# A change to a kernel

A Trainium2 kernel in Tile. Each change is traced through the code before it is run; then its result is given, and at the end why.

## The inputs

From the reference program:

~~~python
D_MODEL = 1024
BATCH = 1
SEQ = 256
DEPTH = 1
F32 = jnp.float32
MEM_LEN = 256
DIFF_HEADS = 8
DIFF_HEAD_DIM = 64
DIFF_V_DIM = 2 * DIFF_HEAD_DIM
ROPE_THETA = 500000.0
ROT_DIM = DIFF_HEAD_DIM // 4
Q_BLOCK = 128
GDN_HEADS = 8
GDN_HEAD_DIM = 128
CONV_WIDTH = 4
CHUNK = 64
MEM_HEADS = 4
MEM_HEAD_DIM = D_MODEL // MEM_HEADS
N_EXPERTS = 32
TOP_K = 4
EXPERT_FF = D_MODEL
SWIGLU_LIMIT = 7.0
SWIGLU_ALPHA = 1.702
EXPERT_BLOCK = 128
DEEPNORM_ALPHA = (2 * DEPTH) ** 0.25
DEEPNORM_BETA = (8 * DEPTH) ** -0.25
DIFF_QK_W = DIFF_HEADS * 2 * DIFF_HEAD_DIM
DIFF_V_W = DIFF_HEADS * DIFF_V_DIM
GDN_W = GDN_HEADS * GDN_HEAD_DIM
IN_SPLITS = (DIFF_QK_W, DIFF_QK_W, DIFF_V_W, GDN_W, GDN_W, GDN_W, GDN_W,
             GDN_HEADS, GDN_HEADS, D_MODEL, D_MODEL)
IN_PROJ_W = 3 * DIFF_QK_W + 4 * GDN_W + 2 * GDN_HEADS + 2 * D_MODEL
kernel_name = "hybrid_diffattn_gdn_moe_deepnorm"
~~~

The reference program's inputs, by name, type and shape:

~~~text
x: float32 [1, 256, 1024]
mem: float32 [1, 256, 1024]
positions: int32 [1, 256]
w_in: float32 [1, 1024, 9232]
diff_lambda_q1: float32 [1, 64]
diff_lambda_k1: float32 [1, 64]
diff_lambda_q2: float32 [1, 64]
diff_lambda_k2: float32 [1, 64]
diff_subln_g: float32 [1, 128]
w_diff_o: float32 [1, 1024, 1024]
gdn_conv_w: float32 [1, 4, 3072]
gdn_A_log: float32 [1, 8]
gdn_dt_bias: float32 [1, 8]
gdn_norm_g: float32 [1, 128]
w_gdn_o: float32 [1, 1024, 1024]
w_mix_o: float32 [1, 1024, 1024]
ln1_g: float32 [1, 1024]
ln1_b: float32 [1, 1024]
w_cq: float32 [1, 1024, 1024]
w_ck: float32 [1, 1024, 1024]
w_cv: float32 [1, 1024, 1024]
w_co: float32 [1, 1024, 1024]
ln2_g: float32 [1, 1024]
ln2_b: float32 [1, 1024]
w_router: float32 [1, 1024, 32]
b_router: float32 [1, 32]
w_exp_in: float32 [1, 32, 1024, 2048]
b_exp_in: float32 [1, 32, 2048]
w_exp_out: float32 [1, 32, 1024, 1024]
b_exp_out: float32 [1, 32, 1024]
ln3_g: float32 [1, 1024]
ln3_b: float32 [1, 1024]
~~~

## The kernel

This version passes the check below. Parts that the changes do not touch are left out, as marked.

~~~python
import math
from contextlib import ExitStack
import numpy as np
import concourse.bacc as bacc
import concourse.bass as bass
import concourse.tile as tile
from concourse import mybir
from concourse.bass_utils import run_bass_kernel_spmd
from concourse.masks import make_identity
from concourse._compat import with_exitstack
F32 = mybir.dt.float32
F32R = mybir.dt.float32r
BF16 = mybir.dt.bfloat16
I32 = mybir.dt.int32
U32 = mybir.dt.uint32
AF = mybir.ActivationFunctionType
OP = mybir.AluOpType
AX = mybir.AxisListType
P = 128
D = 1024
T = 256
NT = T // P
KT = D // P
E = 32
CAP = 64
HD = 8
NB = (2, 3, 3)
ALPHA = 2.0 ** 0.25
LAMBDA_INIT = 0.8 - 0.6 * math.exp(0.0)
NEG = -1.0e30
ROPE_THETA = 500000.0
ROT = 16
DQ, DK, DV, GQ, GK, GV, GZ, GB, GA, GTA, GTB = (
    0, 1024, 2048, 3072, 4096, 5120, 6144, 7168, 7176, 7184, 8208)
@with_exitstack
def layer_kernel(ctx, tc, a, out, dbg=None):
    nc = tc.nc
    dbg = dbg or {}
    def probe(name, src):
        if name in dbg:
            nc.sync.dma_start(dbg[name], src)
    PSUM = bass.MemoryType.PSUM
    left, right = ExitStack(), ExitStack()
    def pool(stack, name, bufs=1, side="left"):
        return stack.enter_context(tc.tile_pool(name=name, bufs=bufs, side=side, reuse_waits="tile"))
    stP = ExitStack()
    pg = stP.enter_context(tc.tile_pool(name="pg", bufs=NB[0], space=PSUM))
    pj = stP.enter_context(tc.tile_pool(name="pj", bufs=NB[1], space=PSUM))
    pp = stP.enter_context(tc.tile_pool(name="pp", bufs=NB[2], space=PSUM))
    keep = pool(ctx, "keep")
    ring = pool(ctx, "ring", bufs=3)
    def gbank(name):
        return pg.tile([P, 512], F32, tag="pg", name=name)
    def jbank(name):
        return pj.tile([P, 512], F32, tag="pj", name=name)
    def bank(name):
        return pp.tile([P, 512], F32, tag="pp", name=name)
    def v4(ps):
        return ps.rearrange("p (u c) -> p u c", u=4)
    def v2(ps, n=2):
        return ps.rearrange("p (u c) -> p u c", u=2)
    stW = ExitStack()
    wk = pool(stW, "wk", side="right")
    tp = pool(stW, "tp", bufs=2, side="right")
    hl = pool(stW, "hl", bufs=2, side="right")
    stA = ExitStack()
    A0 = pool(stA, "A0")
    w_in = a["w_in"]
    def wchunk(view, name):
        w = ring.tile([P, 8, 512], F32, tag="ring", name=name)
        nc.sync.dma_start(w, view)
        return w
    def sq(name, half):
        return a[name][0].rearrange("(k p) n -> p k n", p=P)[:, :, half * 512:half * 512 + 512]
    def split_load(dst, src, name):
        h, l = dst
        view = src.rearrange("(k p) t -> p k t", p=P)
        for q in range(4):
            raw = tp.tile([P, 2, T], F32, tag="u", name=f"{name}raw{q}")
            ks = slice(2 * q, 2 * q + 2)
            nc.sync.dma_start(raw, view[:, ks, :])
            nc.scalar.activation(h[:, ks, :], raw, AF.Copy)
            nc.vector.tensor_tensor(l[:, ks, :], raw, h[:, ks, :], op=OP.subtract)
    def hl_tile(p, tag, name):
        t = p.tile([P, 2, 8, T], F32R, tag=tag, name=name)
        return t[:, 0], t[:, 1]
    xT = hl_tile(A0, "xT", "xT")
    split_load(xT, a["xT"], "xT")
    w_abr = wk.tile([P, KT, 16], F32, name="w_abr")
    nc.gpsimd.dma_start(w_abr, a["w_ab"])
    convw = wk.tile([P, 24, 4], F32, name="convw")
    nc.gpsimd.dma_start(convw, a["conv_wT"].rearrange("p (b w) -> p b w", w=4))
    alog = wk.tile([P, HD], F32, name="alog")
    nc.gpsimd.dma_start(alog, a["gdn_A_log"].to_broadcast([P, HD]))
    dtb = wk.tile([P, HD], F32, name="dtb")
    nc.gpsimd.dma_start(dtb, a["gdn_dt_bias"].to_broadcast([P, HD]))
    posi = wk.tile([P, NT], I32, name="posi")
    nc.gpsimd.dma_start(posi, a["positions"].rearrange("o (t p) -> p (o t)", p=P))
    lamv = wk.tile([P, 4, 64], F32, name="lamv")
    for i, nm in enumerate(("diff_lambda_q1", "diff_lambda_k1", "diff_lambda_q2", "diff_lambda_k2")):
        nc.gpsimd.dma_start(lamv[:, i, :], a[nm].to_broadcast([P, 64]))
    gng = wk.tile([P, 1], F32, name="gng")
    nc.gpsimd.dma_start(gng, a["gdn_norm_g"].rearrange("o p -> p o"))
    slg = wk.tile([P, 1], F32, name="slg")
    nc.gpsimd.dma_start(slg, a["diff_subln_g"].rearrange("o p -> p o"))
    ident = keep.tile([P, P], F32, name="ident")
    make_identity(nc, ident)
    iota_s = keep.tile([P, T], F32, name="iota_s")
    nc.gpsimd.iota(iota_s, pattern=[[1, T]], base=0, channel_multiplier=0,
                   allow_small_or_imprecise_dtypes=True)
    Gt = keep.tile([P, NT, E], F32, name="Gt")
    posm = keep.tile([P, NT, E], F32, name="posm")
    cnt_i = keep.tile([1, E], I32, name="cnt_i")
    identb = wk.tile([P, P], BF16, name="identb")
    nc.vector.tensor_copy(identb, ident)
    ones = wk.tile([P, P], F32, name="ones")
    nc.vector.memset(ones, 1.0)
    rmc = wk.tile([P, P], F32, name="rmc")
    nc.gpsimd.iota(rmc, pattern=[[1, P]], base=0, channel_multiplier=-1,
                   allow_small_or_imprecise_dtypes=True)
    upper = wk.tile([P, P], F32, name="upper")
    nc.vector.tensor_scalar(upper, rmc, 0.0, None, op0=OP.is_ge)
    iota_e = wk.tile([P, E], F32, name="iota_e")
    nc.gpsimd.iota(iota_e, pattern=[[1, E]], base=0, channel_multiplier=0,
                   allow_small_or_imprecise_dtypes=True)
    def rsqrt(p, v, n, tag, steps=3):
        h = p.tile([P, n], I32, tag=tag + "h", name=tag + "h")
        nc.vector.tensor_scalar(h, v.bitcast(I32), 1, None, op0=OP.arith_shift_right)
        s = p.tile([P, n], I32, tag=tag + "s", name=tag + "s")
        nc.vector.tensor_scalar(s, h, -1.0, float(0x5F3759DF), op0=OP.mult, op1=OP.add)
        y = s.bitcast(F32)
        t = p.tile([P, n], F32, tag=tag + "t", name=tag + "t")
        r = p.tile([P, n], F32, tag=tag + "r", name=tag + "r")
        for _ in range(steps):
# ... lines 135 to 139 left out
    def addmask(name, cond, fill):
        f = tp.tile([P, P], F32, tag="same", name=name + "f")
        nc.vector.tensor_scalar(f, rmc, 0.0, fill, op0=cond, op1=OP.mult)
        b = wk.tile([P, P], BF16, name=name)
        nc.vector.tensor_copy(b, f)
        return b
# ... lines 146 to 148 left out
    pidx = wk.tile([P, 1], I32, name="pidx")
    nc.gpsimd.iota(pidx, pattern=[[0, 1]], base=0, channel_multiplier=1)
    fidx = tp.tile([P, P], I32, tag="u", name="fidx")
    nc.gpsimd.iota(fidx, pattern=[[1, P]], base=0, channel_multiplier=0)
    pf = wk.tile([P, 1], F32, name="pf")
    pi2 = wk.tile([P, 1], I32, name="pi2")
    LV = [1, 2, 4, 8, 16, 32, 64]
    MT = {}
    prev = None
    for s in LV + [128]:
        sh = int(math.log2(s))
        fi2 = tp.tile([P, P], I32, tag="th", name=f"fi2_{s}")
# ... lines 161 to 163 left out
        b = tp.tile([P, P], F32, tag="same", name=f"same{s}")
        nc.vector.tensor_copy(b, fi2)
        nc.vector.tensor_scalar(b, b, pf, None, op0=OP.is_equal)
        if s > 1:
            m = wk.tile([P, P], F32, name=f"MT{s // 2}")
            nc.vector.tensor_tensor(m, b, prev, op=OP.subtract)
            if s == 2:
                M1 = wk.tile([P, P], F32, name="M1")
# ... lines 172 to 177 left out
    lprod = tp.tile([P, 2, 64], F32, tag="th", name="lprod")
    nc.vector.tensor_tensor(lprod[:, 0, :], lamv[:, 0, :], lamv[:, 1, :], op=OP.mult)
    nc.vector.tensor_tensor(lprod[:, 1, :], lamv[:, 2, :], lamv[:, 3, :], op=OP.mult)
    lsum = wk.tile([P, 2], F32, name="lsum")
    nc.vector.tensor_reduce(lsum, lprod, axis=AX.X, op=OP.add)
    nc.scalar.activation(lsum, lsum, AF.Exp)
    nlam = wk.tile([P, 1], F32, name="nlam")
# ... lines 185 to 188 left out
    posf = wk.tile([P, NT], F32, name="posf")
    nc.vector.tensor_copy(posf, posi)
    invf = np.power(np.float32(ROPE_THETA), -np.arange(0, ROT, 2, dtype=np.float32) / np.float32(ROT))
    ang = wk.tile([P, NT, 8], F32, name="ang")
    for i in range(8):
        nc.vector.tensor_scalar(ang[:, :, i], posf, float(invf[i]), None, op0=OP.mult)
    rr = wk.tile([P, NT, 8], F32, name="rr")
    rn = wk.tile([P, NT, 8], F32, name="rn")
    MAGIC = 12582912.0
    TWO_PI = 2.0 * math.pi
# ... lines 199 to 209 left out
    PI_LO = 3.1415925
    nc.vector.tensor_scalar(rr, rr, PI_LO, -PI_LO, op0=OP.min, op1=OP.max)
    nc.vector.tensor_scalar(rn, rn, PI_LO, -PI_LO, op0=OP.min, op1=OP.max)
    sin = wk.tile([P, NT, 8], F32, name="sin")
    cos = wk.tile([P, NT, 8], F32, name="cos")
    nc.scalar.activation(sin, rr, AF.Sin)
    nc.scalar.activation(cos, rn, AF.Sin)
    def split(raw, shape, name):
        h = hl.tile(shape, F32R, tag="wh", name=name + "h")
        l = hl.tile(shape, F32R, tag="wl", name=name + "l")
        nc.scalar.activation(h, raw, AF.Copy)
        nc.vector.tensor_tensor(l, raw, h, op=OP.subtract)
        return h, l
    def proj_fm(ps, src, w, cb, name):
        h, l = split(w[:, :, cb * P:(cb + 1) * P], [P, KT, P], f"{name}{cb}")
        for k in range(KT):
            nc.tensor.matmul(ps, h[:, k, :], src[0][:, k, :], start=k == 0, stop=False)
            nc.tensor.matmul(ps, h[:, k, :], src[1][:, k, :], start=False, stop=False)
            nc.tensor.matmul(ps, l[:, k, :], src[0][:, k, :], start=False, stop=k == KT - 1)
# ... lines 229 to 242 left out
    beta = wk.tile([P, NT, HD], F32, name="beta")
    gdec = wk.tile([P, NT, HD], F32, name="gdec")
    ab = wk.tile([P, NT, 16], F32, name="ab")
    w_ab = wk.tile([P, 2, KT, 16], F32R, tag="w_ab", name="w_ab")
# ... lines 247 to 251 left out
        sl = ps_ab[:, t * 16:t * 16 + 16]
# ... lines 253 to 260 left out
    spx = wk.tile([P, NT, HD], F32, name="spx")
    spa = wk.tile([P, NT, HD], F32, name="spa")
    spu = wk.tile([P, NT, HD], F32, name="spu")
# ... lines 264 to 281 left out
    Gc = wk.tile([P, NT, HD], F32, name="Gc")
    Gn = wk.tile([P, NT, HD], F32, name="Gn")
    eG = wk.tile([P, NT, HD], F32, name="eG")
    eGl = wk.tile([P, NT, HD], F32, name="eGl")
# ... lines 286 to 295 left out
    gp = pool(stA1, "gp", bufs=1)
    def split_evac(dst, hs, ts, ps, scale, name):
        h, l = dst[0][:, hs, ts], dst[1][:, hs, ts]
        nc.scalar.activation(h, ps, AF.Copy, scale=scale)
        nc.vector.scalar_tensor_tensor(l, ps, scale, h, op0=OP.mult, op1=OP.subtract)
    def bmask(m):
        return m[:, None, :].to_broadcast([P, 4, P])
    units = [(hl_, c) for hl_ in range(2) for c in range(2)]
    def gdn_proj(g):
        res = []
        ws = [wchunk(w_in[2 * g], f"w_g{g}0"), wchunk(w_in[2 * g + 1], f"w_g{g}1")]
        for i in range(3):
            dst = gp.tile([P, 2, T], F32, tag="qkv"[i] + "T", bufs=2, name=f"{'qkv'[i]}T{g}")
            u = tp.tile([P, 2, T], F32, tag="u", name=f"u{g}{i}")
# ... lines 310 to 319 left out
            th = tp.tile([P, 2, T], F32, tag="th", name=f"th{g}{i}")
# ... lines 321 to 323 left out
        zs = gp.tile([P, NT, 2 * P], F32, tag="zs", bufs=2, name=f"zs{g}")
# ... lines 325 to 330 left out
    def gdn_chain(g, QT, KTt, VT, zs):
        H = [2 * g, 2 * g + 1]
        Hs = slice(2 * g, 2 * g + 2)
        ps_n = gbank(f"ps_n{g}")
        for i, src in enumerate((QT, KTt)):
            s2 = tp.tile([P, 2, T], F32, tag="th", name=f"s2_{i}{g}")
# ... lines 337 to 342 left out
        ss = gp.tile([P, 2, NT, 2], F32, tag="ss", name=f"ss{g}")
# ... lines 344 to 347 left out
        bk = gp.tile([P, NT, 2], F32, tag="bk", name=f"bk{g}")
        nc.vector.tensor_tensor(bk, beta[:, :, Hs], rk, op=OP.mult)
        bk2 = gp.tile([P, NT, 2], F32, tag="bk2", name=f"bk2{g}")
        nc.vector.tensor_tensor(bk2, bk, rk, op=OP.mult)
        nbkg = gp.tile([P, 2], F32, tag="nbkg", name=f"nbkg{g}")
# ... lines 353 to 359 left out
        qkT = gp.tile([P, 4, P], F32, tag="qkT", name=f"qkT{g}")
# ... lines 361 to 369 left out
        L = gp.tile([P, 4, P], F32, tag="L", name=f"L{g}")
# ... lines 371 to 380 left out
        Tm = gp.tile([P, 4, P], F32, tag="Tm", name=f"Tm{g}")
        R = gp.tile([P, 4, P], F32, tag="R", name=f"R{g}")
        ps = gbank(f"ps_lt{g}")
        for u in range(4):
            nc.tensor.transpose(ps[:, u * P:(u + 1) * P], L[:, u, :], ident)
        W = gp.tile([P, 4, P], F32, tag="W", name=f"W{g}")
        nc.vector.tensor_tensor(W, v4(ps), bmask(MT[1]), op=OP.mult)
        nc.vector.tensor_tensor(R, bmask(ident), W, op=OP.subtract)
        nc.vector.tensor_tensor(Tm, L, bmask(M1), op=OP.mult)
        nc.vector.tensor_tensor(Tm, bmask(ident), Tm, op=OP.subtract)
# ... lines 391 to 393 left out
        kx = gp.tile([P, 4, P], F32, tag="kx", name=f"kx{g}")
# ... lines 395 to 400 left out
        vb = gp.tile([P, 4, P], F32, tag="vb", name=f"vb{g}")
# ... lines 402 to 409 left out
        for s in LV[1:]:
# ... lines 411 to 413 left out
            W = gp.tile([P, 4, P], F32, tag="W", name=f"W{g}_{s}")
# ... lines 415 to 424 left out
        go = gp.tile([P, NT, 2, P], F32, tag="go", name=f"go{g}")
# ... lines 426 to 431 left out
        vw = gp.tile([P, 4, P], F32, tag="vw", name=f"vw{g}")
# ... lines 433 to 439 left out
        S = gp.tile([P, 2, P], F32, tag="S", name=f"S{g}")
# ... lines 441 to 450 left out
        v1 = gp.tile([P, 2, P], F32, tag="v1", name=f"v1{g}")
# ... lines 452 to 460 left out
        gss = gp.tile([P, NT, 2], F32, tag="gss", name=f"gss{g}")
        for c in range(NT):
            for hh in range(2):
                j = tp.tile([P, P], F32, tag="same", name=f"gj{g}{c}{hh}")
                nc.scalar.activation(j, go[:, c, hh, :], AF.Square, accum_out=gss[:, c, hh:hh + 1])
        rq2 = gp.tile([P, NT, 2], F32, tag="rq2", name=f"rq2{g}")
# ... lines 467 to 470 left out
        gsc = gp.tile([P, NT, 2], F32, tag="gsc", name=f"gsc{g}")
# ... lines 472 to 476 left out
        ps = gbank(f"ps_goT{g}")
# ... lines 478 to 481 left out
    def diff_v(g2):
        w = wchunk(w_in[12 + g2], f"w_dv{g2}")
        dv = dp.tile([P, NT, 512], F32, tag="dv", name=f"dv{g2}")
        pss = proj_tm(xT, w, 0, 512, f"dv{g2}")
        for t in range(NT):
            nc.scalar.activation(dv[:, t], pss[t], AF.Copy)
        return dv
    def diff_qk(g):
        w = wchunk(w_in[8 + g], f"w_d{g}")
        dT = dp.tile([P, 4, T], F32, tag="dT", name=f"dT{g}")
        pss = proj_tm(xT, w, 0, 512, f"d{g}")
        for t in range(NT):
            nm = f"d{g}{t}"
            tok = dp.tile([P, 512], F32, tag="tok", name="tok" + nm)
# ... lines 496 to 500 left out
            r4 = dp.tile([P, 4, 8, 8], F32, tag="r4", bufs=1, name="r4" + nm)
# ... lines 502 to 514 left out
    def diff_attn(g, dT, dv):
        do = dp.tile([P, NT, 2, P], F32, tag="do", bufs=1, name=f"do{g}")
        dss = dp.tile([P, NT, 2], F32, tag="dss", bufs=1, name=f"dss{g}")
        for hh in range(2):
            h = 2 * g + hh
            ex = dp.tile([P, 2, 2, T], F32, tag="ex", name=f"ex{h}")
            mx = dp.tile([P, 2, 2], F32, tag="mx", name=f"mx{h}")
            se = dp.tile([P, 2, 2], F32, tag="se", name=f"se{h}")
# ... lines 523 to 539 left out
            for t in range(NT):
# ... lines 541 to 544 left out
                for kb in range(t + 1):
                    nc.tensor.transpose(ps[:, (t + kb) * P:(t + kb + 1) * P], ex[:, t, 0, kb * P:(kb + 1) * P],
                                        ident)
            pT = dp.tile([P, 3, P], F32, tag="pT", name=f"pT{h}")
            nc.vector.tensor_copy(pT, ps[:, 0:384].rearrange("p (u c) -> p u c", u=3))
            po = bank(f"ps_do{h}")
            hs = slice((h % 4) * P, (h % 4 + 1) * P)
            nc.tensor.matmul(po[:, 0:P], pT[:, 0, :], dv[:, 0, hs], start=True, stop=True)
            nc.tensor.matmul(po[:, P:T], pT[:, 1, :], dv[:, 0, hs], start=True, stop=False)
            nc.tensor.matmul(po[:, P:T], pT[:, 2, :], dv[:, 1, hs], start=False, stop=True)
            for t in range(NT):
                j = tp.tile([P, P], F32, tag="same", name=f"dj{h}{t}")
# ... lines 557 to 559 left out
        drs = rsqrt(dp, dss.rearrange("p t h -> p (t h)"), 4, "drs").rearrange("p (t h) -> p t h", t=NT)
        ps = bank(f"ps_doT{g}")
        for hh in range(2):
            for t in range(NT):
                nc.vector.tensor_scalar(do[:, t, hh, :], do[:, t, hh, :], drs[:, t, hh:hh + 1], None, op0=OP.mult)
                nc.tensor.transpose(ps[:, hh * T + t * P:hh * T + (t + 1) * P], do[:, t, hh, :], ident)
        split_evac(doT, slice(2 * g, 2 * g + 2), slice(0, T), v2(ps), slg, f"doT{g}")
    cur = gdn_proj(0)
    dv = None
    for g in range(4):
# ... lines 570 to 574 left out
        if g < 3:
            cur = gdn_proj(g + 1)
    for nm, t in (("goT", goT), ("doT", doT)):
        probe(nm + "h", t[0].bitcast(F32))
        probe(nm + "l", t[1].bitcast(F32))
    stA1.close()
    stM = ExitStack()
    mp_ = pool(stM, "mp_", side="right")
    ga = pool(stA, "ga")
    mT = hl_tile(mp_, "mT", "mT")
    gates = []
    for i in range(2):
        gt = ga.tile([P, 8, T], F32, tag=f"gate{i}", name=f"gate{i}")
        gates.append(gt)
    def fm_pairs(src, view, name, done):
        for half in range(2):
            w = wchunk(view(half), f"w_{name}{half}")
            for pr in range(2):
                ps = jbank(f"ps_{name}{half}{pr}")
                for j in range(2):
                    proj_fm(ps[:, j * T:(j + 1) * T], src, w, pr * 2 + j, f"w{name}{half}")
                j0 = half * 4 + pr * 2
                done(slice(j0, j0 + 2), v2(ps))
    for i in range(2):
        fm_pairs(xT, lambda half: w_in[14 + 2 * i + half], f"gt{i}",
                 lambda js, ps: nc.scalar.activation(gates[i][:, js, :], ps, AF.Tanh, scale=0.5))
    def merge_a(js, ps):
        nc.vector.scalar_tensor_tensor(gates[0][:, js, :], gates[0][:, js, :], 1.0, ps, op0=OP.add, op1=OP.mult)
    def merge_b(js, ps):
        g0, g1 = gates[0][:, js, :], gates[1][:, js, :]
        nc.vector.scalar_tensor_tensor(g1, g1, 1.0, ps, op0=OP.add, op1=OP.mult)
        nc.vector.tensor_tensor(g0, g0, g1, op=OP.add)
        split_evac(mT, js, slice(0, T), g0, 0.5, "mT")
    fm_pairs(doT, lambda half: sq("w_diff_o", half), "diffo", merge_a)
    fm_pairs(goT, lambda half: sq("w_gdn_o", half), "gdno", merge_b)
    stA.close()
    late = pool(ctx, "late")
    ring2 = pool(ctx, "ring2", bufs=2)
    x2 = late.tile([P, NT, D], F32, name="x2")
    acc = late.tile([P, NT, D], F32, name="acc")
    bp = pool(stM, "bp", side="right")
    def load_ln(name, p, tag):
        gb = p.tile([P, 2, D], F32, tag=tag, name=name + "_gb")
        nc.gpsimd.dma_start(gb[:, 0], a[name + "_g"].to_broadcast([P, D]))
        nc.gpsimd.dma_start(gb[:, 1], a[name + "_b"].to_broadcast([P, D]))
        return gb
    def layer_norm(p, r, gb, dst):
        st = p.tile([P, 2, 6], F32, tag="ln_st", name="ln_st")
        for i in range(2):
            nc.vector.bn_stats(st[:, i, :], r[:, i * 512:(i + 1) * 512])
        mv = p.tile([P, 2], F32, tag="ln_mv", name="ln_mv")
        nc.vector.bn_aggr(mv, st.rearrange("p a b -> p (a b)"))
        ve = p.tile([P, 1], F32, tag="ln_ve", name="ln_ve")
        nc.vector.tensor_scalar(ve, mv[:, 1:2], 1e-5, None, op0=OP.add)
        rs = rsqrt(p, ve, 1, "ln")
        nc.vector.tensor_scalar(r, r, mv[:, 0:1], rs, op0=OP.subtract, op1=OP.mult)
        nc.vector.tensor_tensor(r, r, gb[:, 0], op=OP.mult)
        nc.vector.tensor_tensor(dst, r, gb[:, 1], op=OP.add)
    def residual(src, wname, res, ln, dst):
        for half in range(2):
            w = wchunk(sq(wname, half), f"{wname}{half}")
            pss = proj_tm(src, w, 0, 512, f"{wname}{half}")
            hs = slice(half * 512, half * 512 + 512)
            for t in range(NT):
                nc.vector.scalar_tensor_tensor(dst[:, t, hs], res[:, t, hs], ALPHA, pss[t],
                                               op0=OP.mult, op1=OP.add)
        for t in range(NT):
            layer_norm(wk, dst[:, t], ln, dst[:, t])
    xt = bp.tile([P, NT, D], F32, tag="xt", name="xt")
    nc.gpsimd.dma_start(xt, a["x"][0].rearrange("(t p) d -> p t d", p=P))
    x1 = bp.tile([P, NT, D], F32, tag="x1", name="x1")
    residual(mT, "w_mix_o", xt, load_ln("ln1", bp, "ln"), x1)
    probe("x1", x1)
    memT = hl_tile(bp, "memT", "memT")
    split_load(memT, a["memT"], "memT")
    mkT = bp.tile([P, 8, T], F32, tag="mkT", name="mkT")
    fm_pairs(memT, lambda half: sq("w_ck", half), "ck",
             lambda js, ps: nc.scalar.activation(mkT[:, js, :], ps, AF.Copy))
    mv_ = bp.tile([P, NT, D], F32, tag="mv", name="mv_")
    for half in range(2):
        w = wchunk(sq("w_cv", half), f"w_cv{half}")
        pss = proj_tm(memT, w, 0, 512, f"cv{half}")
        for t in range(NT):
            nc.scalar.activation(mv_[:, t, half * 512:half * 512 + 512], pss[t], AF.Copy)
    x1T = hl_tile(mp_, "mT", "x1T")
    for t in range(NT):
        for hq in range(2):
            ps = bank(f"ps_x1T{t}{hq}")
            for u in range(4):
                k = hq * 4 + u
                nc.tensor.transpose(ps[:, u * P:(u + 1) * P], x1[:, t, k * P:(k + 1) * P], ident)
            split_evac(x1T, slice(hq * 4, hq * 4 + 4), slice(t * P, (t + 1) * P), v4(ps), 1.0, "x1T")
    cqT = bp.tile([P, 8, T], F32, tag="xt", name="cqT")
    fm_pairs(x1T, lambda half: sq("w_cq", half), "cq",
             lambda js, ps: nc.scalar.activation(cqT[:, js, :], ps, AF.Copy, scale=1.0 / 16.0))
    coT = hl_tile(bp, "memT", "coT")
    for h in range(4):
        ps = bank(f"ps_cs{h}")
        for t in range(NT):
            for b in range(2):
                nc.tensor.matmul(ps[:, t * T:(t + 1) * T], cqT[:, 2 * h + b, t * P:(t + 1) * P],
                                 mkT[:, 2 * h + b, :], start=b == 0, stop=b == 1)
        mx = wk.tile([P, 2], F32, tag="cmx", name=f"cmx{h}")
        se = wk.tile([P, 2], F32, tag="cse", name=f"cse{h}")
        ex = tp.tile([P, 2, T], F32, tag="u", name=f"cex{h}")
        nc.vector.tensor_reduce(mx, v2(ps), axis=AX.X, op=OP.max, negate=True)
# ... lines 681 to 684 left out
        for t in range(NT):
            nc.vector.tensor_scalar(ex[:, t], ex[:, t], se[:, t:t + 1], None, op0=OP.mult)
        ps = bank(f"ps_cpT{h}")
        for t in range(NT):
            for kb in range(2):
                nc.tensor.transpose(ps[:, (kb * 2 + t) * P:(kb * 2 + t + 1) * P],
                                    ex[:, t, kb * P:(kb + 1) * P], ident)
        pT = tp.tile([P, 2, T], F32, tag="th", name=f"cpT{h}")
        nc.vector.tensor_copy(pT, v2(ps))
        ps = bank(f"ps_co{h}")
        for b in range(2):
            j = 2 * h + b
            for kb in range(2):
                nc.tensor.matmul(ps[:, b * T:(b + 1) * T], mv_[:, kb, j * P:(j + 1) * P], pT[:, kb, :],
                                 start=kb == 0, stop=kb == 1)
        split_evac(coT, slice(2 * h, 2 * h + 2), slice(0, T), v2(ps), 1.0, f"coT{h}")
    residual(coT, "w_co", x1, load_ln("ln2", bp, "ln"), x2)
    probe("x2", x2)
    x2T = bp.tile([P, 8, T], F32, tag="mkT", name="x2T")
    for t in range(NT):
        for hq in range(2):
            ps = bank(f"ps_x2T{t}{hq}")
            for u in range(4):
                k = hq * 4 + u
                nc.tensor.transpose(ps[:, u * P:(u + 1) * P], x2[:, t, k * P:(k + 1) * P], ident)
            nc.scalar.activation(x2T[:, hq * 4:hq * 4 + 4, t * P:(t + 1) * P], v4(ps), AF.Copy)
    wr = wk.tile([P, KT, E], F32, tag="w_ab", name="wr")
    nc.gpsimd.dma_start(wr, a["w_router"][0].rearrange("(k p) e -> p k e", p=P))
    br = bp.tile([P, E], F32, name="br")
    nc.gpsimd.dma_start(br, a["b_router"].to_broadcast([P, E]))
    b2 = bp.tile([E, D], F32, tag="mv", name="b2")
    nc.gpsimd.dma_start(b2, a["b_exp_out"][0])
    Mk = bp.tile([P, NT, E], F32, name="Mk")
    for t in range(NT):
        ps = bank(f"ps_r{t}")
        for k in range(KT):
            nc.tensor.matmul(ps[:, :E], x2T[:, k, t * P:(t + 1) * P], wr[:, k, :], start=k == 0,
                             stop=k == KT - 1)
        lg = bp.tile([P, E], F32, tag="lg", name=f"lg{t}")
        nc.vector.tensor_tensor(lg, ps[:, :E], br, op=OP.add)
        m8 = bp.tile([P, 8], F32, tag="m8", name=f"m8{t}")
        i8 = bp.tile([P, 8], U32, tag="i8", name=f"i8{t}")
        nc.vector.max(m8, lg)
        nc.vector.max_index(i8, m8, lg)
        i8f = bp.tile([P, 8], F32, tag="i8f", name=f"i8f{t}")
        nc.vector.tensor_copy(i8f, i8)
        nm = bp.tile([P, 1], F32, tag="nm", name=f"nm{t}")
        nc.vector.tensor_scalar(nm, m8[:, 0:1], -1.0, None, op0=OP.mult)
        e4 = bp.tile([P, 4], F32, tag="e4", name=f"e4{t}")
        s4 = bp.tile([P, 1], F32, tag="s4", name=f"s4{t}")
        nc.scalar.activation(e4, m8[:, 0:4], AF.Exp, bias=nm, accum_out=s4)
        nc.vector.reciprocal(s4, s4)
        nc.vector.tensor_scalar(e4, e4, s4, None, op0=OP.mult)
        oh = bp.tile([P, E], F32, tag="oh", name=f"oh{t}")
        for j in range(4):
            nc.vector.tensor_scalar(oh, iota_e, i8f[:, j:j + 1], None, op0=OP.is_equal)
            if j == 0:
                nc.vector.tensor_copy(Mk[:, t], oh)
                nc.vector.tensor_scalar(Gt[:, t], oh, e4[:, j:j + 1], None, op0=OP.mult)
            else:
                nc.vector.tensor_tensor(Mk[:, t], Mk[:, t], oh, op=OP.add)
                nc.vector.scalar_tensor_tensor(Gt[:, t], oh, e4[:, j:j + 1], Gt[:, t], op0=OP.mult, op1=OP.add)
    ps = bank("ps_pos")
    nc.tensor.matmul(ps[:, 0:E], upper, Mk[:, 0], start=True, stop=True)
    nc.tensor.matmul(ps[:, E:2 * E], ones, Mk[:, 0], start=True, stop=False)
    nc.tensor.matmul(ps[:, E:2 * E], upper, Mk[:, 1], start=False, stop=True)
    nc.vector.tensor_tensor(posm.rearrange("p t e -> p (t e)"), ps[:, 0:2 * E],
                            Mk.rearrange("p t e -> p (t e)"), op=OP.mult)
    nc.vector.tensor_scalar(posm, posm, -1.0, None, op0=OP.add)
    nc.tensor.matmul(ps[0:1, 128:128 + E], ones[:, 0:1], Mk[:, 0], start=True, stop=False)
    nc.tensor.matmul(ps[0:1, 128:128 + E], ones[:, 0:1], Mk[:, 1], start=False, stop=True)
    nc.vector.tensor_copy(cnt_i, ps[0:1, 128:128 + E])
    probe("Gt", Gt)
    probe("posm", posm)
    gT = bp.tile([E, T], F32, tag="xt", name="gT")
    ps = bank("ps_gT")
    for t in range(NT):
        nc.tensor.transpose(ps[:E, t * P:(t + 1) * P], Gt[:, t], ident)
    nc.vector.tensor_copy(gT, ps[:E, :T])
    for t in range(NT):
        for half in range(2):
            hs = slice(half * 512, half * 512 + 512)
            ps = bank(f"ps_b2{t}{half}")
            nc.tensor.matmul(ps, gT[:, t * P:(t + 1) * P], b2[:, hs], start=True, stop=True)
            nc.vector.scalar_tensor_tensor(acc[:, t, hs], x2[:, t, hs], ALPHA, ps, op0=OP.mult, op1=OP.add)
    stM.close()
    stW.close()
    stP.close()
    pg = ctx.enter_context(tc.tile_pool(name="pg2", bufs=4, space=PSUM))
    pp = ctx.enter_context(tc.tile_pool(name="pp2", bufs=4, space=PSUM))
    stE = ExitStack()
    mp = pool(stE, "mp", side="right")
    md = pool(stE, "md", bufs=2, side="right")
    ring3 = pool(ctx, "ring3", bufs=4)
    b1 = mp.tile([E, 2 * D], F32, name="b1")
    nc.gpsimd.dma_start(b1, a["b_exp_in"][0])
    nslot = [0]
    RINGS = ((ring, "ring"),) * 3 + ((ring2, "ring2"),) * 2 + ((ring3, "ring3"),) * 4
    def echunk(shape, view, name):
        p, tag = RINGS[nslot[0] % len(RINGS)]
        nslot[0] += 1
        w = p.tile(shape, F32, tag=tag, name=name)
        nc.sync.dma_start(w, view)
        return w
    def gather(oh, n, name):
        xg = md.tile([P, KT, n], F32, tag=f"xg{n}", bufs=2 if n > CAP else 1, name=name)
        per = 512 // n
        for k0 in range(0, KT, per):
            ps = bank(name + f"p{k0}")
            for k in range(k0, k0 + per):
                for t in range(NT):
                    nc.tensor.matmul(ps[:, (k - k0) * n:(k - k0 + 1) * n], x2[:, t, k * P:(k + 1) * P],
                                     oh[:, t, :], start=t == 0, stop=t == NT - 1)
            nc.scalar.activation(xg[:, k0:k0 + per, :], ps.rearrange("p (k n) -> p k n", n=n), AF.Copy)
        return xg
    def expert_block(e, w1, w2, xg, ct, nm):
        pgt = gbank("pgt" + nm)
        pup = gbank("pup" + nm)
        sel = ident[0:E, e:e + 1].to_broadcast([E, CAP])
        for i, ps in enumerate((pgt, pup)):
            for j in range(2):
                nc.tensor.matmul(ps[j * CAP:(j + 1) * CAP, :], sel,
                                 b1[:, i * D + j * 512:i * D + j * 512 + 512], start=True, stop=False)
        for k in range(KT):
            w = w1[k // 2][:, k % 2, :]
            for i, ps in enumerate((pgt, pup)):
                for j in range(2):
                    nc.tensor.matmul(ps[j * CAP:(j + 1) * CAP, :], xg[:, k, :],
                                     w[:, i * D + j * 512:i * D + j * 512 + 512],
                                     start=False, stop=k == KT - 1)
        def h_tile(n):
            return md.tile([P, 512], F32, tag="h", bufs=4, name=n + nm)
        hg, hu, th = h_tile("hg"), h_tile("hu"), h_tile("th")
        nc.vector.tensor_scalar(hg, pgt, 7.0, None, op0=OP.min)
        nc.vector.tensor_scalar(hu, pup, 7.0, -7.0, op0=OP.min, op1=OP.max)
        nc.scalar.activation(th, hg, AF.Tanh, scale=0.851)
        nc.vector.scalar_tensor_tensor(hu, hu, 1.0, hg, op0=OP.add, op1=OP.mult)
        nc.vector.scalar_tensor_tensor(hu, th, 1.0, hu, op0=OP.add, op1=OP.mult)
        pt = bank("pt" + nm)
        for u in range(4):
            nc.tensor.transpose(pt[:, u * P:(u + 1) * P], hu[:, u * P:(u + 1) * P], ident)
        at = h_tile("at")
        at = at.rearrange("p (u c) -> p u c", u=4)
        nc.scalar.activation(at, v4(pt), AF.Copy, scale=0.5)
        py = bank("py" + nm)
        for k in range(KT):
            lhs = at[:, k % 4, (k // 4) * CAP:(k // 4 + 1) * CAP]
            for j in range(2):
                nc.tensor.matmul(py[j * CAP:(j + 1) * CAP, :], lhs,
                                 w2[k // 4][:, k % 4, j * 512:(j + 1) * 512],
                                 start=k == 0, stop=k == KT - 1)
        y = h_tile("y")
        nc.scalar.activation(y, py, AF.Copy)
        for t in range(NT):
            for j in range(2):
                pc = bank(f"pc{t}{j}" + nm)
                rows = slice(j * CAP, (j + 1) * CAP)
                nc.tensor.matmul(pc, ct[rows, t * P:(t + 1) * P], y[rows, :], start=True, stop=True)
                hs = slice(j * 512, j * 512 + 512)
                nc.vector.tensor_tensor(acc[:, t, hs], acc[:, t, hs], pc, op=OP.add)
    def onehot(e, n, base, cap, nm):
        oh = md.tile([P, NT, n, cap], F32, tag=f"oh{n}", bufs=1, name="oh" + nm)
        og = md.tile([P, NT, n, 2, cap], F32, tag=f"og{n}", bufs=1, name="og" + nm)
        for t in range(NT):
            nc.vector.tensor_tensor(oh[:, t], posm[:, t, e:e + n, None].to_broadcast([P, n, cap]),
                                    iota_s[:, None, base:base + cap].to_broadcast([P, n, cap]), op=OP.is_equal)
            for j in range(2):
                nc.vector.tensor_tensor(og[:, t, :, j, :], oh[:, t],
                                        Gt[:, t, e:e + n, None].to_broadcast([P, n, cap]), op=OP.mult)
        return oh, og
    def gate_rows(og, i, nm):
        ps = bank("pct" + nm)
        for t in range(NT):
            nc.tensor.transpose(ps[:, t * P:(t + 1) * P], og[:, t, i].rearrange("p a s -> p (a s)"), ident)
        ct = md.tile([P, T], F32, tag="ct", name="ct" + nm)
        nc.vector.tensor_copy(ct, ps[:, :T])
        return ct
    def extra_block(e, w1, w2, b):
        nm = f"x{e}_{b}"
        oh, og = onehot(e, 1, b * CAP, CAP, nm)
        xg = gather(oh[:, :, 0, :], CAP, "xg" + nm)
        expert_block(e, w1, w2, xg, gate_rows(og, 0, nm), nm)
    w1v = a["w_exp_in"][0]
    w2v = a["w_exp_out"][0]
    GRP = 2
    for e in range(E):
        if e % GRP == 0:
            oh, og = onehot(e, GRP, 0, CAP, f"g{e}")
            xg = gather(oh.rearrange("p t n s -> p t (n s)"), GRP * CAP, f"xg{e}")
        w1 = [echunk([P, 2, 2 * D], w1v[e, 2 * P * c:2 * P * (c + 1), :].rearrange("(k p) n -> p k n", p=P),
                     f"w1_{e}_{c}") for c in range(4)]
        w2 = [echunk([P, 4, D], w2v[e, 4 * P * c:4 * P * (c + 1), :].rearrange("(k p) n -> p k n", p=P),
                     f"w2_{e}_{c}") for c in range(2)]
        i = e % GRP
        expert_block(e, w1, w2, xg[:, :, i * CAP:(i + 1) * CAP], gate_rows(og, i, f"{e}"), f"{e}")
        cnt = nc.values_load(cnt_i[0:1, e:e + 1])
        with tc.If(cnt > CAP):
            extra_block(e, w1, w2, 1)
            with tc.If(cnt > 2 * CAP):
                extra_block(e, w1, w2, 2)
                extra_block(e, w1, w2, 3)
    ln3 = load_ln("ln3", ring, "ring")
    for t in range(NT):
        layer_norm(mp, acc[:, t], ln3, acc[:, t])
        nc.sync.dma_start(out[0, t * P:(t + 1) * P, :], acc[:, t])
    stE.close()
_PLAIN = ["x", "positions", "diff_lambda_q1", "diff_lambda_k1", "diff_lambda_q2", "diff_lambda_k2",
          "diff_subln_g", "w_diff_o", "gdn_A_log", "gdn_dt_bias", "gdn_norm_g", "w_gdn_o", "w_mix_o",
          "ln1_g", "ln1_b", "w_cq", "w_ck", "w_cv", "w_co", "ln2_g", "ln2_b", "w_router", "b_router",
          "w_exp_in", "b_exp_in", "w_exp_out", "b_exp_out", "ln3_g", "ln3_b"]
def layout(inputs):
    arr = {n: np.ascontiguousarray(inputs[n]) for n in _PLAIN}
# ... lines 897 to 908 left out
    cols = np.concatenate(cols)
    arr["w_in"] = np.ascontiguousarray(w[:, cols].reshape(KT, P, 18, 512).transpose(2, 1, 0, 3))
    arr["w_ab"] = np.ascontiguousarray(w[:, GB:GB + 16].reshape(KT, P, 16).transpose(1, 0, 2))
    return arr
def build(arr, dbg_shapes=None):
    nc = bacc.Bacc("TRN2", target_bir_lowering=False, num_devices=1)
    a = {n: nc.dram_tensor(f"in_{n}_dram", v.shape, mybir.dt.from_np(v.dtype), kind="ExternalInput").ap()
         for n, v in arr.items()}
    out = nc.dram_tensor("out_0_dram", (1, T, D), F32, kind="ExternalOutput").ap()
    dbg = {n: nc.dram_tensor(f"dbg_{n}", s, F32, kind="ExternalOutput").ap()
           for n, s in (dbg_shapes or {}).items()}
    with tile.TileContext(nc) as tc:
        layer_kernel(tc, a, out, dbg)
    return nc
def kernel(**inputs):
    arr = layout(inputs)
    nc = build(arr)
    r = run_bass_kernel_spmd(nc, [{f"in_{n}_dram": v for n, v in arr.items()}], core_ids=[0])
    return r.results[0]["out_0_dram"]
~~~

## The check

Each version is built for the chip and then run in the instruction-level simulator with its race detector on. The run must end, and the outputs must be finite and agree with the reference within bounds. A version can fail by a data race, a semaphore race, a deadlock, NaN or inf, wrong values, a read of memory that it has not written, or a refusal by the build. The simulator fills memory that was never written with NaN and refuses most reads of bytes that still belong to an earlier tile. Tile gives a tile its slot at its first write; tiles of one tag take their slots in the order in which the code first writes them, while other ready work may be reordered; a deadlock over slots is found when the kernel is built.

## Change 1, to the kernel above

~~~diff
--- before.py
+++ after.py
@@ -25,6 +25,7 @@
 CAP = 64
 HD = 8
 NB = (2, 3, 3)
+NRING = (3, 2, 4)
 ALPHA = 2.0 ** 0.25
 LAMBDA_INIT = 0.8 - 0.6 * math.exp(0.0)
 NEG = -1.0e30
@@ -48,7 +49,7 @@
     pj = stP.enter_context(tc.tile_pool(name="pj", bufs=NB[1], space=PSUM))
     pp = stP.enter_context(tc.tile_pool(name="pp", bufs=NB[2], space=PSUM))
     keep = pool(ctx, "keep")
-    ring = pool(ctx, "ring", bufs=3)
+    ring = pool(ctx, "ring", bufs=NRING[0])
     def gbank(name):
         return pg.tile([P, 512], F32, tag="pg", name=name)
     def jbank(name):
@@ -609,10 +610,23 @@
     fm_pairs(goT, lambda half: sq("w_gdn_o", half), "gdno", merge_b)
     stA.close()
     late = pool(ctx, "late")
-    ring2 = pool(ctx, "ring2", bufs=2)
+    ring2 = pool(ctx, "ring2", bufs=NRING[1])
     x2 = late.tile([P, NT, D], F32, name="x2")
     acc = late.tile([P, NT, D], F32, name="acc")
     bp = pool(stM, "bp", side="right")
+    b1 = late.tile([3 * E, 2 * D], BF16, name="b1")
+    sel3 = late.tile([3 * E, E], BF16, name="sel3")
+    braw = ring2.tile([3 * E, 2 * D], F32, tag="ring2", name="braw")
+    for i in range(3):
+        rows = slice(i * E, (i + 1) * E)
+        nc.gpsimd.dma_start(braw[rows, :], a["b_exp_in"][0])
+        nc.vector.tensor_copy(sel3[rows, :], ident[rows, rows])
+    nc.vector.tensor_copy(b1, braw)
+    for i in (1, 2):
+        for j in range(i, 3):
+            rows = slice(j * E, (j + 1) * E)
+            nc.vector.tensor_tensor(braw[rows, :], braw[rows, :], b1[rows, :], op=OP.subtract)
+            nc.vector.tensor_copy(b1[rows, :], braw[rows, :])
     def load_ln(name, p, tag):
         gb = p.tile([P, 2, D], F32, tag=tag, name=name + "_gb")
         nc.gpsimd.dma_start(gb[:, 0], a[name + "_g"].to_broadcast([P, D]))
@@ -642,7 +656,7 @@
             layer_norm(wk, dst[:, t], ln, dst[:, t])
     xt = bp.tile([P, NT, D], F32, tag="xt", name="xt")
     nc.gpsimd.dma_start(xt, a["x"][0].rearrange("(t p) d -> p t d", p=P))
-    x1 = bp.tile([P, NT, D], F32, tag="x1", name="x1")
+    x1 = acc
     residual(mT, "w_mix_o", xt, load_ln("ln1", bp, "ln"), x1)
     probe("x1", x1)
     memT = hl_tile(bp, "memT", "memT")
@@ -773,13 +787,10 @@
     pg = ctx.enter_context(tc.tile_pool(name="pg2", bufs=4, space=PSUM))
     pp = ctx.enter_context(tc.tile_pool(name="pp2", bufs=4, space=PSUM))
     stE = ExitStack()
-    mp = pool(stE, "mp", side="right")
     md = pool(stE, "md", bufs=2, side="right")
-    ring3 = pool(ctx, "ring3", bufs=4)
-    b1 = mp.tile([E, 2 * D], F32, name="b1")
-    nc.gpsimd.dma_start(b1, a["b_exp_in"][0])
+    ring3 = pool(ctx, "ring3", bufs=NRING[2])
     nslot = [0]
-    RINGS = ((ring, "ring"),) * 3 + ((ring2, "ring2"),) * 2 + ((ring3, "ring3"),) * 4
+    RINGS = ((ring, "ring"),) * NRING[0] + ((ring2, "ring2"),) * NRING[1] + ((ring3, "ring3"),) * NRING[2]
     def echunk(shape, view, name):
         p, tag = RINGS[nslot[0] % len(RINGS)]
         nslot[0] += 1
@@ -797,95 +808,113 @@
                                      oh[:, t, :], start=t == 0, stop=t == NT - 1)
             nc.scalar.activation(xg[:, k0:k0 + per, :], ps.rearrange("p (k n) -> p k n", n=n), AF.Copy)
         return xg
-    def expert_block(e, w1, w2, xg, ct, nm):
+    def h_tile(name):
+        return md.tile([P, 512], F32, tag="h", bufs=3, name=name)
+    def expert_ff(e, w1, w2, xg, swap, nm):
         pgt = gbank("pgt" + nm)
         pup = gbank("pup" + nm)
-        sel = ident[0:E, e:e + 1].to_broadcast([E, CAP])
+        sel = sel3[:, e:e + 1].to_broadcast([3 * E, CAP])
         for i, ps in enumerate((pgt, pup)):
             for j in range(2):
                 nc.tensor.matmul(ps[j * CAP:(j + 1) * CAP, :], sel,
                                  b1[:, i * D + j * 512:i * D + j * 512 + 512], start=True, stop=False)
-        for k in range(KT):
-            w = w1[k // 2][:, k % 2, :]
+        for c in range(4):
             for i, ps in enumerate((pgt, pup)):
-                for j in range(2):
-                    nc.tensor.matmul(ps[j * CAP:(j + 1) * CAP, :], xg[:, k, :],
-                                     w[:, i * D + j * 512:i * D + j * 512 + 512],
-                                     start=False, stop=k == KT - 1)
-        def h_tile(n):
-            return md.tile([P, 512], F32, tag="h", bufs=4, name=n + nm)
-        hg, hu, th = h_tile("hg"), h_tile("hu"), h_tile("th")
+                for kk in range(2):
+                    for j in range(2):
+                        nc.tensor.matmul(ps[j * CAP:(j + 1) * CAP, :], xg[:, 2 * c + kk, :],
+                                         w1[c][:, kk, i * D + j * 512:i * D + j * 512 + 512],
+                                         start=False, stop=c == 3 and kk == 1)
+        hg, th, hu = h_tile("hg" + nm), h_tile("th" + nm), h_tile("hu" + nm)
         nc.vector.tensor_scalar(hg, pgt, 7.0, None, op0=OP.min)
+        nc.scalar.activation(th, hg, AF.Tanh, scale=0.851)
+        nc.vector.scalar_tensor_tensor(hg, th, 1.0, hg, op0=OP.add, op1=OP.mult)
         nc.vector.tensor_scalar(hu, pup, 7.0, -7.0, op0=OP.min, op1=OP.max)
-        nc.scalar.activation(th, hg, AF.Tanh, scale=0.851)
         nc.vector.scalar_tensor_tensor(hu, hu, 1.0, hg, op0=OP.add, op1=OP.mult)
-        nc.vector.scalar_tensor_tensor(hu, th, 1.0, hu, op0=OP.add, op1=OP.mult)
         pt = bank("pt" + nm)
         for u in range(4):
             nc.tensor.transpose(pt[:, u * P:(u + 1) * P], hu[:, u * P:(u + 1) * P], ident)
-        at = h_tile("at")
-        at = at.rearrange("p (u c) -> p u c", u=4)
+        at = h_tile("at" + nm).rearrange("p (u c) -> p u c", u=4)
         nc.scalar.activation(at, v4(pt), AF.Copy, scale=0.5)
         py = bank("py" + nm)
         for k in range(KT):
             lhs = at[:, k % 4, (k // 4) * CAP:(k // 4 + 1) * CAP]
             for j in range(2):
+                hf = 1 - j if swap else j
                 nc.tensor.matmul(py[j * CAP:(j + 1) * CAP, :], lhs,
-                                 w2[k // 4][:, k % 4, j * 512:(j + 1) * 512],
+                                 w2[k // 4][:, k % 4, hf * 512:(hf + 1) * 512],
                                  start=k == 0, stop=k == KT - 1)
-        y = h_tile("y")
-        nc.scalar.activation(y, py, AF.Copy)
-        for t in range(NT):
-            for j in range(2):
-                pc = bank(f"pc{t}{j}" + nm)
-                rows = slice(j * CAP, (j + 1) * CAP)
-                nc.tensor.matmul(pc, ct[rows, t * P:(t + 1) * P], y[rows, :], start=True, stop=True)
-                hs = slice(j * 512, j * 512 + 512)
-                nc.vector.tensor_tensor(acc[:, t, hs], acc[:, t, hs], pc, op=OP.add)
-    def onehot(e, n, base, cap, nm):
-        oh = md.tile([P, NT, n, cap], F32, tag=f"oh{n}", bufs=1, name="oh" + nm)
-        og = md.tile([P, NT, n, 2, cap], F32, tag=f"og{n}", bufs=1, name="og" + nm)
-        for t in range(NT):
-            nc.vector.tensor_tensor(oh[:, t], posm[:, t, e:e + n, None].to_broadcast([P, n, cap]),
-                                    iota_s[:, None, base:base + cap].to_broadcast([P, n, cap]), op=OP.is_equal)
-            for j in range(2):
-                nc.vector.tensor_tensor(og[:, t, :, j, :], oh[:, t],
-                                        Gt[:, t, e:e + n, None].to_broadcast([P, n, cap]), op=OP.mult)
-        return oh, og
-    def gate_rows(og, i, nm):
+        return py
+    def add_out(ct, y, rows, t, half, nm):
+        pc = bank(f"pc{t}{half}" + nm)
+        nc.tensor.matmul(pc, ct[rows, t * P:(t + 1) * P], y[rows, :], start=True, stop=True)
+        hs = slice(half * 512, half * 512 + 512)
+        nc.vector.tensor_tensor(acc[:, t, hs], acc[:, t, hs], pc, op=OP.add)
+    def gate_rows(og, sl, nm, tag):
         ps = bank("pct" + nm)
         for t in range(NT):
-            nc.tensor.transpose(ps[:, t * P:(t + 1) * P], og[:, t, i].rearrange("p a s -> p (a s)"), ident)
-        ct = md.tile([P, T], F32, tag="ct", name="ct" + nm)
+            nc.tensor.transpose(ps[:, t * P:(t + 1) * P], og[:, t, sl].rearrange("p a s -> p (a s)"), ident)
+        ct = md.tile([P, T], F32, tag=tag, bufs=1, name=tag + nm)
         nc.vector.tensor_copy(ct, ps[:, :T])
         return ct
+    def onehot(experts, base, nm):
+        n, e = len(experts), experts[0]
+        oh = md.tile([P, NT, n, CAP], F32, tag=f"oh{n}", bufs=1, name="oh" + nm)
+        og = md.tile([P, NT, n + 1, CAP], F32, tag=f"og{n}", bufs=1, name="og" + nm)
+        for t in range(NT):
+            nc.vector.tensor_tensor(oh[:, t], posm[:, t, e:e + n, None].to_broadcast([P, n, CAP]),
+                                    iota_s[:, None, base:base + CAP].to_broadcast([P, n, CAP]), op=OP.is_equal)
+            nc.vector.tensor_tensor(og[:, t, 0:n], oh[:, t],
+                                    Gt[:, t, e:e + n, None].to_broadcast([P, n, CAP]), op=OP.mult)
+            nc.vector.tensor_copy(og[:, t, n], og[:, t, 0])
+        return oh, og
     def extra_block(e, w1, w2, b):
         nm = f"x{e}_{b}"
-        oh, og = onehot(e, 1, b * CAP, CAP, nm)
+        oh, og = onehot([e], b * CAP, nm)
         xg = gather(oh[:, :, 0, :], CAP, "xg" + nm)
-        expert_block(e, w1, w2, xg, gate_rows(og, 0, nm), nm)
+        ct = gate_rows(og, slice(0, 2), nm, "ct0")
+        py = expert_ff(e, w1, w2, xg, False, nm)
+        y = h_tile("y" + nm)
+        nc.scalar.activation(y, py, AF.Copy)
+        for t in range(NT):
+            for half in range(2):
+                add_out(ct, y, slice(half * CAP, (half + 1) * CAP), t, half, nm)
     w1v = a["w_exp_in"][0]
     w2v = a["w_exp_out"][0]
-    GRP = 2
-    for e in range(E):
-        if e % GRP == 0:
-            oh, og = onehot(e, GRP, 0, CAP, f"g{e}")
-            xg = gather(oh.rearrange("p t n s -> p t (n s)"), GRP * CAP, f"xg{e}")
-        w1 = [echunk([P, 2, 2 * D], w1v[e, 2 * P * c:2 * P * (c + 1), :].rearrange("(k p) n -> p k n", p=P),
-                     f"w1_{e}_{c}") for c in range(4)]
-        w2 = [echunk([P, 4, D], w2v[e, 4 * P * c:4 * P * (c + 1), :].rearrange("(k p) n -> p k n", p=P),
-                     f"w2_{e}_{c}") for c in range(2)]
-        i = e % GRP
-        expert_block(e, w1, w2, xg[:, :, i * CAP:(i + 1) * CAP], gate_rows(og, i, f"{e}"), f"{e}")
-        cnt = nc.values_load(cnt_i[0:1, e:e + 1])
-        with tc.If(cnt > CAP):
-            extra_block(e, w1, w2, 1)
-            with tc.If(cnt > 2 * CAP):
-                extra_block(e, w1, w2, 2)
-                extra_block(e, w1, w2, 3)
+    def prepare(pr):
+        oh, og = onehot([2 * pr, 2 * pr + 1], 0, f"g{pr}")
+        xg = gather(oh.rearrange("p t n s -> p t (n s)"), 2 * CAP, f"xg{pr}")
+        return xg, og
+    nxt = prepare(0)
+    for pr in range(E // 2):
+        xg, og = nxt
+        Y = [md.tile([P, 512], F32, tag=f"Y{i}", bufs=1, name=f"Y{i}_{pr}") for i in range(2)]
+        for i in range(2):
+            e = 2 * pr + i
+            w1 = [echunk([P, 2, 2 * D], w1v[e, 2 * P * c:2 * P * (c + 1), :].rearrange("(k p) n -> p k n", p=P),
+                         f"w1_{e}_{c}") for c in range(4)]
+            w2 = [echunk([P, 4, D], w2v[e, 4 * P * c:4 * P * (c + 1), :].rearrange("(k p) n -> p k n", p=P),
+                         f"w2_{e}_{c}") for c in range(2)]
+            py = expert_ff(e, w1, w2, xg[:, :, i * CAP:(i + 1) * CAP], i == 1, f"{e}")
+            for j in range(2):
+                rows = slice(j * CAP, (j + 1) * CAP)
+                nc.scalar.activation(Y[j ^ i][rows, :], py[rows, :], AF.Copy)
+            if i == 1:
+                cts = [gate_rows(og, slice(j, j + 2), f"{pr}_{j}", f"ct{j}") for j in range(2)]
+                if pr + 1 < E // 2:
+                    nxt = prepare(pr + 1)
+            cnt = nc.values_load(cnt_i[0:1, e:e + 1])
+            with tc.If(cnt > CAP):
+                extra_block(e, w1, w2, 1)
+                with tc.If(cnt > 2 * CAP):
+                    extra_block(e, w1, w2, 2)
+                    extra_block(e, w1, w2, 3)
+        for t in range(NT):
+            for half in range(2):
+                add_out(cts[half], Y[half], slice(0, P), t, half, f"{pr}")
     ln3 = load_ln("ln3", ring, "ring")
     for t in range(NT):
-        layer_norm(mp, acc[:, t], ln3, acc[:, t])
+        layer_norm(md, acc[:, t], ln3, acc[:, t])
         nc.sync.dma_start(out[0, t * P:(t + 1) * P, :], acc[:, t])
     stE.close()
 _PLAIN = ["x", "positions", "diff_lambda_q1", "diff_lambda_k1", "diff_lambda_q2", "diff_lambda_k2",
~~~

### Trace

1. The hunks, in order.
 - `NRING = (3, 2, 4)`, `ring` and `ring2`: the same counts, now named.
 - `b1`, `sel3` (BF16) go to `late`; `braw` is a `ring2` tile; three DMAs and DVE splits are added.
 - `x1 = acc`: the 8 KiB `x1` tile leaves `bp`.
 - `mp` is gone; `md` serves the last layer norm; `ring3` and `RINGS` use `NRING`.
 - `expert_ff`: K=96 bias matmul, reordered loops, tag `h` with 3 bufs, `swap`, returns `py`.
 - `add_out`, `gate_rows(og, sl, nm, tag)` with `bufs=1`, `onehot` with n+1 blocks, `extra_block` on tag `"ct0"`.
 - The main loop goes by pairs: `Y0`, `Y1`, `cts`, `prepare(pr + 1)`, `If`, then `add_out`.

2. Do the bias rows hold the right split? `nc.vector.tensor_copy(b1, braw)` puts bf16(b) in all 96 rows. i=1, j=1: rows 32-63 of `braw` lose the high part and `b1` there takes the middle part. i=1, j=2 does the same for rows 64-95. i=2, j=2 subtracts the middle part from rows 64-95 and stores the low part. The three groups sum to b nearly to fp32. `ident[rows, rows]` is a 32×32 identity for each group, so column e of `sel3` has a one at rows e, 32+e and 64+e. Both inputs of each subtract start in the same quadrant. All 96 rows of `braw` are filled by the three DMAs before the full copy, so no NaN is read.

3. Is the BF16 bias legal ahead of fp32 matmuls into the same bank? The output is fp32 PSUM, both bias operands are BF16, and K=96 starts at partition 0. `start=True` on rows 0-63 and 64-127 clears the bits of disjoint quadrants, which the Trainium skill's PSUM page gives as the zero region (bank × written quadrants). The two groups are independent.

4. Space and the old bytes under `braw`. Late left side: ring 48 KiB, ring2 32, ring3 64, late 16 + 4 plus 128 B or less, keep about 2, so about 166 KiB. `md`: h 6, xg128 8, xg64 2, oh/og about 4, ct0/ct1 2, Y0/Y1 4, plus statistics, below 28 KiB. That is some 194 KiB against about 208. In the earlier phase `late` gains about 4 KiB and `bp` drops 8. `braw` is 8 KiB in a 16 KiB slot, the first tile of `ring2`, and is released after the last subtract and copy; a later chunk that takes its slot waits for that.

5. `x1 = acc`: is x1 overwritten before its last read? `residual(coT, "w_co", x1, ..., x2)` reads it, and the write `acc[:, t, hs]` from `x2[:, t, hs], ALPHA, ps` comes later in the code on the same tile. The overlap is tracked, and that write also needs x2. It closes.

6. Tag `h`, 3 slots. First writes in code order: hg, th, hu, then `at`, which needs a slot that hg or th has given up. The last read of hg is `scalar_tensor_tensor(hu, hu, 1.0, hg, ...)`, which stands before the transposes that feed `at`. Next expert: hg, th and hu take slots that th, hg, hu (free after its transposes) and `at` (free after the py matmuls) have given up. Each release precedes its taker and does not depend on it. In an extra block `y` comes fifth and the same argument holds.

7. Do the swapped halves meet the right gates? i=0: Y[0] rows 0-63 = half 0 of the even expert, Y[1] rows 64-127 = its half 1. i=1 with swap: py rows 0-63 are half 1, going to Y[1][0:64]; rows 64-127 are half 0, going to Y[0][64:128]. `cts[0]` takes blocks 0,1 (even, odd) and `cts[1]` blocks 1,2 (odd, even). They match. For n=1, `og` has (e, e), which fits `y` in both row halves.

8. Tags of the pair loop.
 - `og2`, `oh2`, one slot each: `cts` reads `og` before `prepare(pr + 1)` writes the next; `oh` is read by the preceding gather.
 - `xg128`, two slots: the current and the next pair.
 - `Y0`, `Y1`: read by the `add_out` at the end of the pair, before the next pair's first write.
 - Rings: the six chunks of expert e stay live through its `If`; nine slots serve that, and the takers come later.
 
 These settle.

9. Tag `ct0`, one slot. Writers: `cts = [gate_rows(og, slice(j, j + 2), f"{pr}_{j}", f"ct{j}") ...]` gives `ct0` to cts[0], and `ct = gate_rows(og, slice(0, 2), nm, "ct0")` in `extra_block` asks for `ct0` again in the same pool `md`. Pair 0, i=0: the `If` of e=0 creates up to three extra `ct0` tiles; each is read by its own `add_out` and freed before the next, and no cts is live. i=1: cts[0] takes the single slot. Then the `If` of e=1 traces `extra_block(1, w1, w2, 1)`, whose `nc.vector.tensor_copy(ct, ps[:, :T])` is the first write of another `ct0` tile. The slot is held until the last reader of cts[0], which is `add_out(cts[half], Y[half], slice(0, P), t, half, f"{pr}")` with half=0, t=1, written after the `If`.

10. Could that reader run ahead of the `If`? Its operands cts[0] and Y[0] are ready before the `If`. Its output, though, is `pc = bank(...)`, tag `pp` of `pp2`. First writes in one tag keep code order, and the extra block's own `pp` tiles (gather banks, `pct`, `pt`, `py`, `pc`) stand earlier. The reader's bank thus cannot be first written until those inside the `If` have been, and the `If` is one scheduling unit. So the extra `ct0` waits for cts[0] to be released, the release waits for the post-`If` matmul, and that matmul waits for the `If`. The cycle is closed.

11. Does it need an expert with more than 64 tokens? No: the body is traced and given slots whatever `cnt` is, so e=1 meets the cycle at build. In the removed code each main `ct` tile's readers stood before the `If`; that safeguard went.

12. Weighing: arithmetic, operands, space and the other tags hold on the printed lines. The single-slot `ct0`, held across an `If` that wants the same slot, cannot be satisfied on any schedule that keeps tag order. The forecast is a deadlock over slots, found at the build, at pair 0's second expert.

Verdict before the run: it deadlocks (chance of passing: 4 in 100).

### Result

The version deadlocked.

~~~text
DeadlockException: Deadlock detected!
Tile ogg2_7462 (needed by I-7464, InstTensorTensor from kernel.py::867) is waiting for a slot of tag 'og2' of pool 'md' (bufs=1); all of that tag's slots are held by ogg1_6527.
Tile ohg3_8396 (needed by I-8398, InstTensorTensor from kernel.py::865) is waiting for a slot of tag 'oh2' of pool 'md' (bufs=1); all of that tag's slots are held by ohg2_7461.
Tile ct0x1_1_6593 (needed by I-6562, BassTileConditionalBlock from kernel.py::907) is waiting for a slot of tag 'ct0' of pool 'md' (bufs=1); all of that tag's slots are held by ct00_0_6519.
Tile w1_2_3_6932 (needed by I-6933, InstDMACopy from kernel.py::798) is waiting for a slot of tag 'ring3' of pool 'ring3' (bufs=4); all of that tag's slots are held by w1_1_0_6432, w1_1_1_6434, w1_1_2_6436, w1_2_2_6930.
Tile w1_3_0_7367 (needed by I-7368, InstDMACopy from kernel.py::798) is waiting for a slot of tag 'ring' of pool 'ring' (bufs=3); all of that tag's slots are held by w1_1_3_6438, w2_1_0_6440, w2_1_1_6442.
Tile w1_3_3_7373 (needed by I-7374, InstDMACopy from kernel.py::798) is waiting for a slot of tag 'ring2' of pool 'ring2' (bufs=2); all of that tag's slots are held by w1_2_0_6926, w1_2_1_6928.
If the tiles on a line above must be live at the same time, raise bufs= for their tag or give some of them another tag.
  line 954, in kernel: nc = build(arr)
  line 949, in build: with tile.TileContext(nc) as tc:
~~~

## Trying a fix

Steps 9 to 11 found it: `ct0x1_1_6593`, needed by the conditional block I-6562, wants the one `ct0` slot of `md`, held by `ct00_0_6519`. The extra block needs a slot of its own, so its call takes a separate tag; the other lines wait behind it.

~~~diff
--- before.py
+++ after.py
@@ -873,5 +873,5 @@
         oh, og = onehot([e], b * CAP, nm)
         xg = gather(oh[:, :, 0, :], CAP, "xg" + nm)
-        ct = gate_rows(og, slice(0, 2), nm, "ct0")
+        ct = gate_rows(og, slice(0, 2), nm, "ctx")
         py = expert_ff(e, w1, w2, xg, False, nm)
         y = h_tile("y" + nm)
~~~

Tag `ctx` is written only inside the `If`, and each of its tiles is read by its own `add_out` before the next one's first write, so one slot serves it. `ct0` and `ct1` may then stay live across the `If`. The cost is 1 KiB per partition, on an estimate of about 194 KiB against 208. Left-out lines may shift that total, and a fault in the values could still show, but the remaining tags close. Chance of passing: 90 in 100.

The patched version passed the check.

The run confirms the forecast for the check; the patched version was not run on a chip. The patch cures the fault for the check and gives up no overlap and no part of the change, at 1 KiB per partition. That the other lines wait behind the block is borne out: all cleared with it. No run tested the other hunks alone.

## Why change 1 failed

The rule that decides the case: a tile holds its slot until its last access, and tiles of one tag are first written in code order. The check's description gives the tag order; that the `If` is placed as one unit comes from how Tile schedules conditional blocks. Before the change, each main `ct` tile's readers stood in `expert_block`, ahead of the `If`.

On a chip. The build stops while the instructions are being ordered, so no program exists and nothing reaches a chip.

The trace in hindsight. The forecast was right. Steps 9 and 10 decided it and hold, and the block came at pair 0's second expert, as step 12 said. Step 10's link through the `pp` banks rests on the tag-order rule; the message does not print it. The pass with `"ctx"` settles for the check the doubts on space, the `h` slots, the swapped halves, `x1 = acc` and the split bias in the patched version, since those lines are unchanged.

To carry over. When a tile's last reader is moved behind a Tile `If`, list the tags first written inside that `If`: a tag that has no slot left for the block beside the still-live tiles (here a tag with one slot) closes a cycle if their readers must follow the block, and the untaken branch counts because it is given slots at build.
